# Transformer layer: two FFNs, memory, differential and gated linear attention mixers

A Trainium2 kernel in Tile, and a series of changes to it. Each change is traced through the code, then its result is given.

The kernel runs one layer over 288 tokens: a first FFN, a mixing stage of memory attention, differential attention and gated linear attention, then a second FFN and a final norm. Weights arrive in chunks on the sync queue and are split into high and low float32r halves. The tensor engine multiplies the chunks, while the vector and scalar engines normalise, exponentiate and move results between PSUM and SBUF. Side work is queued as steps in first-in, first-out threads (`t_main`, `t_mem`, `t_diff`, `t_gla`), which `side()` and `need(...)` interleave with the matrix products. Tiles of one tag share a fixed number of slots, and semaphores derived from the traced reads and writes order the engines.

## The inputs

The reference program's inputs, by name, type and shape:

~~~text
x_prompt: float32 [1, 256, 2048]
x_sample: float32 [1, 32, 2048]
mem_prompt: float32 [1, 256, 2048]
cache_diff_k: float32 [1, 1, 128, 4, 128]
cache_diff_v: float32 [1, 1, 128, 4, 128]
state_gla: float32 [1, 1, 4, 128, 256]
cache_mem_k: float32 [1, 1, 256, 4, 128]
cache_mem_v: float32 [1, 1, 256, 4, 128]
rel_bias_table: float32 [32, 4]
norm_ffn1: float32 [1, 2048]
w_ffn1_in: float32 [1, 2048, 11008]
w_ffn1_out: float32 [1, 5504, 2048]
norm_mix: float32 [1, 2048]
w_in: float32 [1, 2048, 5136]
w_gla_g2: float32 [1, 16, 512]
b_gla_g: float32 [1, 512]
gla_out_norm: float32 [1, 256]
diff_q_norm: float32 [1, 64]
diff_k_norm: float32 [1, 64]
diff_lambda: float32 [1, 4, 64]
diff_out_norm: float32 [1, 128]
mem_norm: float32 [1, 2048]
w_mem_kv: float32 [1, 2048, 1024]
mem_q_norm: float32 [1, 128]
mem_k_norm: float32 [1, 128]
w_o: float32 [1, 2048, 2048]
norm_ffn2: float32 [1, 2048]
w_ffn2_in: float32 [1, 2048, 11008]
w_ffn2_out: float32 [1, 5504, 2048]
norm_final: float32 [1, 2048]
~~~

## The kernel

This version passes the check below. Parts that the changes do not touch are left out, as marked.

~~~python
import math
from collections import deque
from contextlib import ExitStack
import concourse.bass as bass
import concourse.tile as tile
from concourse import mybir
from concourse.masks import make_identity
from concourse._compat import with_exitstack
F32 = mybir.dt.float32
F32R = mybir.dt.float32r
I32 = mybir.dt.int32
AF = mybir.ActivationFunctionType
ALU = mybir.AluOpType
AX = mybir.AxisListType
PSUM = bass.MemoryType.PSUM
DRAM = bass.MemoryType.DRAM
P = 128
NT = 288
D = 2048
KB = 16
NF = 43
EPS = 1e-6
NEG = -1e30
LAM0 = 0.8 - 0.6 * math.exp(-0.0)
TT = ((0, 128), (128, 128), (256, 32))
ACT_SET = "natural_log_exp_and_others"
C_GQ, C_GK, C_GV, C_GR, C_GLR, C_DQ, C_DK, C_DV, C_MQ = 0, 512, 1024, 2048, 3072, 3088, 3600, 4112, 4624
G_MEM, G_F1, G_MQ, G_MIX, G_F2, G_FIN, G_BG, G_GO, G_DO, G_DQ, G_N = 0, 16, 32, 33, 49, 65, 81, 85, 87, 88, 89
AHEAD = 3
# ... lines 30 to 38 left out
):
    nc = tc.nc
    pe, dve, act, sp = nc.tensor, nc.vector, nc.scalar, nc.sync
    def pool(name, bufs=1, **kw):
        return ctx.enter_context(tc.tile_pool(name=name, bufs=bufs, **kw))
# ... lines 44 to 53 left out
    def c4(name):
        return c4p.tile([P, 1024], F32, tag="c4", name=name)
    def s1(name):
        return ps1.tile([P, 512], F32, tag="s1", name=name)
    def s2(name):
        return ps2.tile([P, 2, 512], F32, tag="s2", name=name)
    def sm(name):
        return smp.tile([P, 32], F32, tag="sm", name=name)
    def sq2(name):
        return sqp.tile([P, 2, NT], F32, tag="sq", name=name)
    def mm(out, lhsT, rhs, start=True, stop=True):
        pe.matmul(out, lhsT, rhs, start=start, stop=stop)
    def tr(out, in_):
        k = in_.shape[0]
        pe.transpose(out, in_, ident[:k, :k])
    def tt(out, a, b, op):
        dve.tensor_tensor(out, a, b, op=op)
    def mul(out, a, b):
        dve.tensor_tensor(out, a, b, op=ALU.mult)
    def ts(out, a, s):
        dve.tensor_scalar(out, a, s, None, op0=ALU.mult)
    def stt(out, a, s, b, op0, op1):
        dve.scalar_tensor_tensor(out, a, s, b, op0=op0, op1=op1)
    def split(hi, lo, src):
        act.copy(hi, src)
        tt(lo, src, hi.bitcast(F32), ALU.subtract)
    def gscale(out, src, g):
        act.activation(out, src, AF.Copy, scale=g)
    def gsplit(hi, lo, src, g):
        gscale(hi, src, g)
        stt(lo, src, g, hi.bitcast(F32), ALU.mult, ALU.subtract)
    def exp_tables():
        act.preload_act_table_set(ACT_SET)
    chunks = []
    def add_group(w, r0, nks, cols, nc_):
        for nk in nks:
            chunks.append((w, r0, nk, cols, nc_))
            r0 += nk * P
    HALVES = ((0, 22), (22, 43))
    def kparts(n):
        return [4] * (n // 4) + ([n % 4] if n % 4 else [])
    def add_ffn(wi, wo):
        F = NF * P
# ... lines 97 to 108 left out
    MIX = [(k, c, g) for k, c, n in (("dq", C_DQ, 2), ("dk", C_DK, 2), ("mq", C_MQ, 2), ("dv", C_DV, 2),
# ... lines 110 to 125 left out
    def load_chunk(i):
        w, r0, nk, cols, nc_ = chunks[i]
        t = wsp.tile([P, 1024], F32, tag="ws", name=f"ws{i}")
        n = nc_ * len(cols)
        v = t[:, :nk * n].rearrange("p (k c) -> p k c", c=n)
        for j, c0 in enumerate(cols):
            sp.dma_start(v[:, :, j * nc_:(j + 1) * nc_],
                         w[r0:r0 + nk * P, c0:c0 + nc_].rearrange("(k p) c -> p k c", p=P))
        staged[i] = t
    def split_chunk(i):
        w, r0, nk, cols, nc_ = chunks[i]
        n = nc_ * len(cols)
        t = staged.pop(i)
        wh = wrp.tile([P, 1024], F32R, tag="wh", name=f"wh{i}")
        wl = wrp.tile([P, 1024], F32R, tag="wl", name=f"wl{i}")
        split(wh[:, :n * nk], wl[:, :n * nk], t[:, :n * nk])
        halved[i] = tuple(a[:, :nk * n].rearrange("p (k c) -> p k c", c=n) for a in (wh, wl))
    def loads_to(i):
        while nxt[0] <= min(i, len(chunks) - 1):
            load_chunk(nxt[0])
            nxt[0] += 1
    def splits_to(i):
        while nxt[1] <= min(i, len(chunks) - 1):
            split_chunk(nxt[1])
            nxt[1] += 1
    def consume():
        i = nxt[2]
        nxt[2] += 1
        a = AHEAD if i >= 6 else 2
        splits_to(i + a)
        loads_to(i + a + 3)
        return chunks[i][2], halved.pop(i)
    class Thread:
        def __init__(self, lag):
            self.q, self.lag, self.ready = deque(), lag, 0
        def add(self, fn, mark=None, lag=None, delay=1, after=None):
            if not self.q:
                self.ready = max(self.ready, nxt[2] + delay)
            self.q.append((fn, mark, self.lag if lag is None else lag, after))
        def can(self):
            return self.q and self.ready <= nxt[2] and (self.q[0][3] is None or self.q[0][3] in done)
        def step(self):
            fn, mark, lag, after = self.q.popleft()
            if after:
                need(after)
            fn()
            self.ready = nxt[2] + lag
            if mark:
                done.add(mark)
# ... lines 175 to 185 left out
    def side(most=2):
        for t in threads:
            if most and t.can():
                t.step()
                most -= 1
    def need(mark):
        while mark not in done:
            t = next(t for t in threads if any(x[1] == mark for x in t.q))
            t.step()
    def gemm(nchunk, xs, nblk=2):
        ps = psm.tile([P, 2, 512], F32, tag="m", name=f"m{nxt[2]}")
# ... lines 197 to 215 left out
    def open_ffn():
        st = ExitStack()
        fstack[0] = (st, st.enter_context(tc.tile_pool(name=f"h{nxt[2]}", bufs=1)),
                     st.enter_context(tc.tile_pool(name=f"ft{nxt[2]}", bufs=1)))
    def close_ffn():
        fstack[0][0].close()
    open_ffn()
    ft = fstack[0][2]
    gmem = ft.tile([16, P], F32, name="gmem")
    sp.dma_start(gmem, mem_norm.rearrange("o (r c) -> (o r) c", c=P))
    mems = {}
    def load_mem(j, parts=1):
        t = mems[j] = c4(f"mem{j}").rearrange("p (m c) -> p m c", c=512)
        src = mem_prompt[0, :, j * 512:(j + 1) * 512].rearrange("(m p) c -> p m c", p=P)
        n = 512 // parts
        for k in range(parts):
            cs = slice(k * n, (k + 1) * n)
            sp.dma_start(t[:, :, cs], src[:, :, cs])
            if parts > 1:
                loads_to(k)
# ... lines 236 to 239 left out
    def load_x(half, t):
        t0, n = TT[t]
        a = c4(f"x{half}{t}")
        src = x_prompt[0, t0:t0 + n] if t < 2 else x_sample[0]
        sp.dma_start(a[:n, :], src[:, half * 1024:(half + 1) * 1024])
        xtiles[half, t] = a
    garow = ft.tile([17, P], F32, name="garow")
    exp_tables()
    ident = const.tile([P, P], F32, name="ident")
    make_identity(nc, ident)
    ones = const.tile([P, P], F32, name="ones")
    dve.memset(ones, 1.0)
    x_res = const.tile([P, KB, NT], F32, name="x_res")
    uh = const.tile([P, KB, NT], F32R, name="uh")
    ul = const.tile([P, KB, NT], F32R, name="ul")
    acc = const.tile([P, NT], F32, name="acc")
    G = const.tile([P, G_N], F32, name="G")
    dkc = const.tile([P, 4, P], F32, name="dkc")
    dvc = const.tile([P, 512], F32, name="dvc")
    Bx = const.tile([P, 4, 384], F32, name="Bx")
    Bs = const.tile([P, 160], F32, name="Bs")
    lam = const.tile([P, 1], F32, name="lam")
    mkn = ft.tile([P, P], F32, name="mkn")
    gdk = const.tile([P, 64], F32, name="gdk")
    mats = const.tile([P, 544], F32, name="mats")
    bones, tri, smask = mats[:, 0:128], mats[:, 128:256], mats[:, 256:544]
    bcols = bones.rearrange("p (b c) -> p b c", c=64)[:, :, 0]
    def gcol(i):
        return G[:, i:i + 1]
    def rsq(out, src, n, rows=P, scale=1.0, tiles=None):
        w = src.shape[1]
        v, r, t = tiles or (sm(f"rs{k}")[:rows, :w] for k in range(3))
        dve.tensor_scalar(v, src, 1.0 / n, EPS, op0=ALU.mult, op1=ALU.add)
        act.activation(r, v, AF.Ln)
        act.activation(r, r, AF.Exp, scale=-0.5)
        mul(t, v, r)
        stt(t, t, -0.5 * scale, r, ALU.mult, ALU.mult)
        stt(out, t, 1.5 * scale, r, ALU.add, ALU.mult)
    def rsq_all(out, sums, v, n):
        ps = s1("sums")
        mm(ps[:, :NT], ones, sums)
        rsq(out, ps[:, :NT], n, tiles=(v, out, sums))
    T3 = (0, 128, 160)
    def tok_sums(ps, block):
        for t, t0 in enumerate(T3):
            mm(ps[:, t:t + 1], block[:, t0:t0 + P], ones[:, 0:1])
    fresh = [True]
    def prep_sq(i):
        sq = sq2("sq")
        act.activation(sq, x_res[:, 2 * i:2 * i + 2, :], AF.Square)
        if fresh[0]:
            tt(acc, sq[:, 0, :], sq[:, 1, :], ALU.add)
            fresh[0] = False
        else:
            for j in range(2):
                tt(acc, acc, sq[:, j, :], ALU.add)
    def prep_u(i, g0):
        for b in (2 * i, 2 * i + 1):
            gsplit(uh[:, b, :], ul[:, b, :], x_res[:, b, :], gcol(g0 + b))
    Rt = {}
    def later_R(name):
        def f():
            R = const.tile([P, NT], F32, tag="R", name=f"R_{name}")
            rsq_all(R, acc, sq2("rw")[:, 0, :], float(D))
            fresh[0] = True
            Rt[0] = R
        t_main.add(f, f"R_{name}")
    def Rb(n):
        return Rt[0].unsqueeze(1).to_broadcast([P, n, NT])
    hp = fstack[0][1]
    mTh = hp.tile([P, 22, NT], F32R, tag="hh", name="mTh").rearrange("p a t -> p (a t)")[:, :4096]
    mTl = hp.tile([P, 22, NT], F32R, tag="hl", name="mTl").rearrange("p a t -> p (a t)")[:, :4096]
# ... lines 312 to 316 left out
    tr(pt[:, :16], gmem)
    act.copy(G[:, :16], pt[:, :16])
    def mem_piece(i):
        j, q = divmod(i, 2)
        for k in range(2):
            kb = 2 * i + k
            ps = s1(f"mt{kb}")[:, :256]
            for m in range(2):
                tr(ps[:, m * P:(m + 1) * P], mems[j][:, m, (2 * q + k) * P:(2 * q + k + 1) * P])
            gsplit(mTh[:, kb, :], mTl[:, kb, :], ps, gcol(G_MEM + kb))
    def mem_squares(j):
        for m in range(2):
            act.activation(mems[j][:, m, :], mems[j][:, m, :], AF.Square, accum_out=mss[:, 4 * m + j:4 * m + j + 1])
    def gains_a():
        pt = s1("gT")
        tr(pt[:, :17], garow)
        act.copy(G[:, 16:33], pt[:, :17])
    def x_step(i):
        half, o = divmod(i, 4)
        ps = s2(f"xt{i}")
        for b in range(2):
            for t, (t0, n) in enumerate(TT):
                c = (2 * o + b) * P
                tr(ps[:, b, t0:t0 + n], xtiles[half, t][:n, c:c + P])
        act.copy(x_res[:, 2 * i:2 * i + 2, :], ps[:, :, :NT])
        prep_u(i, G_F1)
        prep_sq(i)
    mkT_p, mv_p = {}, {}
    def mem_group(g):
        ps = psm.tile([P, 2, 512], F32, tag="m", name=f"mm{g}")
# ... lines 347 to 354 left out
        for ci in range(8):
# ... lines 356 to 366 left out
            if g == 0:
# ... lines 368 to 379 left out
                if ci == 6:
                    t_main.add(gains_a)
                    for i in range(8):
                        t_main.add(lambda i=i: x_step(i), f"x{i}")
            if ci < 7:
                side()
        return ps
    def view(name):
        return c4(name).rearrange("p (m c) -> p m c", c=512)
    psk = mem_group(0)
    km = ft.tile([P, 2, 512], F32, tag="km", name="km")
    ks = sm("ks")
    km8 = km.rearrange("p m (h d) -> p (m h) d", d=P)
    def km_r():
        sp.dma_start(mkn, mem_k_norm.partition_broadcast(P))
        dve.reduce_sum(mrs[:, 0:2], mss[:, 0:8].rearrange("p (m j) -> p m j", j=4), axis=AX.X)
        rsq(mrs[:, 2:4], mrs[:, 0:2], float(D))
    def km_0():
        for m in range(2):
            ts(km[:, m, :], psk[:, m, :], mrs[:, 2 + m:3 + m])
    def km_a():
        s = ft.tile([P, 2, 512], F32, tag="kq", name="kq")
        act.activation(s, km, AF.Square)
        dve.reduce_sum(ks[:, 0:8], s.rearrange("p m (h d) -> p (m h) d", d=P), axis=AX.X)
        rsq(ks[:, 8:16], ks[:, 0:8], 128.0)
    def km_b():
        for j in range(8):
            stt(km8[:, j, :], km8[:, j, :], ks[:, 8 + j:9 + j], mkn, ALU.mult, ALU.mult)
        sp.dma_start(mem_k_prompt[0, 0].rearrange("(m p) h d -> p m (h d)", p=P), km)
    def km_c():
        mkT_p[0] = c4("mkT_p").rearrange("p (h m) -> p h m", m=256)
        for g in range(2):
            pv = s1(f"mkt{g}").rearrange("p (h m) -> p h m", m=256)
            for h in range(2):
                for m in range(2):
                    tr(pv[:, h, m * P:(m + 1) * P], km8[:, 4 * m + 2 * g + h, :])
            gscale(mkT_p[0][:, 2 * g:2 * g + 2, :], pv, gcol(G_MQ))
    side()
    t_mem.add(km_r, lag=3)
    t_mem.add(km_0)
    psv = mem_group(1)
    mv_p = view("mv_p")
    def mv_0():
        for m in range(2):
            ts(mv_p[:, m, :], psv[:, m, :], mrs[:, 2 + m:3 + m])
    def mv_1():
        sp.dma_start(mem_v_prompt[0, 0].rearrange("(m p) h d -> p m (h d)", p=P), mv_p)
    need("x7")
    mv_0()
    for f in (mv_1, km_a, km_b, km_c):
# ... lines 430 to 432 left out
    S = {}
    def lam_a():
        ld = S["ld"] = sq2("ld").rearrange("p a c -> p (a c)")[:, :256]
        sp.dma_start(ld, diff_lambda[0].rearrange("a d -> (a d)").unsqueeze(0).partition_broadcast(P))
        sp.dma_start(gdk, diff_k_norm.partition_broadcast(P))
        sp.dma_start(mats, c_mats[:, 128:672])
    def lam_b():
        l4 = S.pop("ld").rearrange("p (a b d) -> p a b d", a=2, b=2)
        pr = sq2("pr").rearrange("p a c -> p (a c)")[:, :128].rearrange("p (a d) -> p a d", d=64)
        mul(pr, l4[:, :, 0, :], l4[:, :, 1, :])
        lt = S["lt"] = sm("lt")
        dve.reduce_sum(lt[:, 0:2], pr, axis=AX.X)
        act.activation(lt[:, 2:4], lt[:, 0:2], AF.Exp)
        stt(lam, lt[:, 2:3], LAM0, lt[:, 3:4], ALU.add, ALU.subtract)
    def gains_b():
        a = S["grow"] = c4("grow")[:, :P]
        for r, n, src in ((G_MIX, 16, norm_mix), (G_F2, 16, norm_ffn2), (G_FIN, 16, norm_final), (G_BG, 4, b_gla_g),
                          (G_GO, 2, gla_out_norm), (G_DO, 1, diff_out_norm)):
            sp.dma_start(a[r - 33:r - 33 + n, :], src.rearrange("o (r c) -> (o r) c", c=P))
        for c in range(2):
            sp.dma_start(a[G_DQ - 33:G_DQ - 32, c * 64:(c + 1) * 64], diff_q_norm)
    def gains_c():
        pt = s1("gT")
        n = G_N - 33
        tr(pt[:, :n], S.pop("grow")[:n, :])
        act.copy(G[:, 33:], pt[:, :n])
        ts(gcol(G_DO), gcol(G_DO), 1.0 - LAM0)
    def mks_a():
        S["mks"] = view("mks")
        sp.dma_start(S["mks"], cache_mem_k[0, 0].rearrange("(m p) h d -> p m (h d)", p=P))
        S["mv_s"] = view("mv_s")
        sp.dma_start(S["mv_s"], cache_mem_v[0, 0].rearrange("(m p) h d -> p m (h d)", p=P))
    def mks_b(g):
        if g == 0:
            S["mkT_s"] = c4("mkT_s").rearrange("p (h m) -> p h m", m=256)
        pv = s1(f"mks{g}").rearrange("p (h m) -> p h m", m=256)
        for h in range(2):
            for m in range(2):
                tr(pv[:, h, m * P:(m + 1) * P], S["mks"][:, m, (2 * g + h) * P:(2 * g + h + 1) * P])
        gscale(S["mkT_s"][:, 2 * g:2 * g + 2, :], pv, gcol(G_MQ))
    def dks_a():
        S["dks"] = c4("dks")
        sp.dma_start(S["dks"][:, :512], cache_diff_k[0, 0].rearrange("p h d -> p (h d)"))
        sp.dma_start(dvc, cache_diff_v[0, 0].rearrange("p h d -> p (h d)"))
    def dks_b():
        pt_ = s1("dkst")
        for h in range(4):
            tr(pt_[:, h * P:(h + 1) * P], S["dks"][:, h * P:(h + 1) * P])
        gscale(dkc.rearrange("p h k -> p (h k)"), pt_, gcol(G_DQ))
    bias_d = dram.tile([4, 384], F32, name="bias_d")
    def bias_a():
        a = S["oh"] = c4("oh")
        sp.dma_start(a[:32, :384], c_onehot)
        sp.dma_start(a[:32, 384:388], rel_bias_table)
        sp.dma_start(a[:, 800:928], c_mats[:, 0:128])
    def bias_b():
        a = S["oh"]
        ps = s1("brow")
        mm(ps[:4, :384], a[:32, 384:388], a[:32, :384])
        act.copy(a[:4, 400:784], ps[:4, :384])
    def bias_c():
        sp.dma_start(bias_d, S["oh"][:4, 400:784])
    def bias_d_():
        a = S["hank"] = c4("hank").rearrange("p (h c) -> p h c", c=256)
        sp.dma_start(a, bass.AP(bias_d.tensor, bias_d.offset, [[1, P], [384, 4], [1, 256]]))
    def bias_e(g):
        pv = s1(f"bt{g}").rearrange("p (h c) -> p h c", c=256)
        for h in range(2):
            mm(pv[:, h, :], S["oh"][:, 800:928], S["hank"][:, 2 * g + h, :])
        act.copy(Bx[:, 2 * g:2 * g + 2, 128:384], pv)
    def bias_f():
        for h in range(4):
            sp.dma_start(Bs[32 * h:32 * h + 32, :], Bx[0:32, h, 128:288])
    def bias_g():
        dve.memset(Bx[0:64, :, 320:384], NEG)
        dve.tensor_copy(Bx[:, :, 0:128], Bx[:, :, 256:384])
    def wg2_a():
        S["wg2"] = c4("wg2")[:16, :512]
        sp.dma_start(S["wg2"], w_gla_g2[0])
    def s0_a():
        a = S["s0"] = c4("s0_s").rearrange("p (h e) -> p h e", e=256)
        sp.dma_start(a, state_gla[0, 0].rearrange("h d e -> d h e"))
    for f in (lam_a, lam_b, gains_b, gains_c, mks_a, lambda: mks_b(0), lambda: mks_b(1), dks_a, dks_b, bias_a, bias_b, bias_c, bias_d_,
              lambda: bias_e(0), lambda: bias_e(1), bias_f, bias_g):
        t_mem.add(f, lag=4)
    t_mem.add(wg2_a)
    t_mem.add(s0_a, "prep")
    def ffn(tag, mark, g_next, final=False):
        hp, fp = fstack[0][1], fstack[0][2]
        def ft(nm, bufs):
            return fp.tile([P, 2, NT], F32, tag=nm, bufs=bufs, name=f"{nm}_{tag}")
        def u(k):
            return uh[:, k, :], ul[:, k, :]
        for half, (a, b) in enumerate(HALVES):
            hh = hp.tile([P, 22, NT], F32R, tag="hh", name=f"hh{tag}{half}")
            hl = hp.tile([P, 22, NT], F32R, tag="hl", name=f"hl{tag}{half}")
            f = a
            while f < b:
                pair = f + 1 < b
                n = 2 if pair else 1
                ps = gemm(4, u)
                need(mark)
                gs = ft("gs", 1)[:, :n]
                sg = ft("sg", 2)[:, :n]
                mul(gs, ps[:, :n, :NT], Rb(n))
                act.activation(gs, gs, AF.Silu)
                mul(sg, gs, Rb(n))
                if pair:
                    side()
# ... lines 542 to 545 left out
                hm = ft("hm", 1)[:, :n]
                mul(hm, up, sg)
                split(hh[:, f - a:f - a + n, :], hl[:, f - a:f - a + n, :], hm)
                f += n
# ... lines 550 to 552 left out
            for g in range(8):
                ps = gemm(len(kparts(b - a)), lambda k: (hh[:, k, :], hl[:, k, :]))
                xs = x_res[:, 2 * g:2 * g + 2, :]
                if final and half == 1 and g == 7:
                    sq = sq2("sql")
                    last_sq.append(sq)
                    for j in range(2):
                        stt(xs[:, j, :], ps[:, j, :NT], 0.5, xs[:, j, :], ALU.mult, ALU.add)
                        act.activation(sq[:, j, :], xs[:, j, :], AF.Square)
                else:
                    stt(xs, ps[:, :, :NT], 0.5, xs, ALU.mult, ALU.add)
# ... lines 564 to 570 left out
    ffn("a", "R_ffn1", G_MIX)
    need("prep")
    close_ffn()
    mstack = ExitStack()
    t4p = mstack.enter_context(tc.tile_pool(name="t4p", bufs=8))
    mxp = mstack.enter_context(tc.tile_pool(name="mxp", bufs=1))
    tlp = mstack.enter_context(tc.tile_pool(name="tlp", bufs=2))
    ttp = mstack.enter_context(tc.tile_pool(name="ttp", bufs=3))
    def t4(name, dt=F32):
        return t4p.tile([P, 4, NT], dt, tag="t4", name=name)
    def tL(name):
        return tlp.tile([P, 768], F32, tag="tL", name=name)
    def tT(name):
        return ttp.tile([P, 512], F32, tag="tT", name=name)
    cdh = mxp.tile([P, 8, NT], F32R, name="cdh")
    cdl = mxp.tile([P, 8, NT], F32R, name="cdl")
    aTs = [mxp.tile([P, NT], F32, name=f"aT{i}") for i in range(2)]
    for a in aTs:
        dve.memset(a, 0.0)
    dec = mxp.tile([P, 4, 5], F32, name="dec")
    junk = mxp.tile([P, P], F32, name="junk")
    glr = mxp.tile([16, NT], F32, name="glr")
    rsm = mxp.tile([P, 9], F32, name="rsm")
    rsd = mxp.tile([P, 18], F32, name="rsd")
    osum = mxp.tile([P, 18], F32, name="osum")
    M = {}
    MS = 128 ** -0.5
    def head_sums(thread, key, rhs, n, w, out, scale):
        st = {}
        def a(g):
            if g == 0:
                st["sq"] = {}
            sq = st["sq"][g] = sq2("hsq")
            act.activation(sq, M[key][:, 2 * g:2 * g + 2, :], AF.Square)
        def b():
            ps = s1(f"hs_{key}")
            for g in range(2):
                for j in range(2):
                    h = 2 * g + j
                    for t in range(2):
                        c = (t * 4 + h) * w
                        mm(ps[:, c:c + w], st["sq"][g][:, j, t * P:(t + 1) * P], rhs)
                    mm(ps[32 * h:32 * h + 32, 8 * w:9 * w], st["sq"][g][:, j, 256:288], rhs)
            rsq(out, ps[:, 0:9 * w], n, scale=scale)
        thread.add(lambda: (a(0), a(1)))
        thread.add(b)
    def mem_a(i):
# ... lines 618 to 628 left out
    def mem_e(i):
# ... lines 630 to 633 left out
        m = st["m"] = sm("mx")
        dve.reduce_max(m[:, 0:n], sv, axis=AX.X)
        stt(m[:, 2:2 + n], m[:, 0:n], -1.0, rs, ALU.mult, ALU.mult)
        for q in range(n):
            act.activation(p[:, q, :], sv[:, q, :], AF.Exp, bias=m[:, 2 + q:3 + q], scale=rs[:, q:q + 1],
                           accum_out=m[:, 4 + q:5 + q])
    def mem_n(i):
        st = M["mem", i]
        m, p = st["m"], st["p"]
        n = p.shape[1]
        dve.reciprocal(m[:, 6:6 + n], m[:, 4:4 + n])
        for q in range(n):
            ts(p[:, q, :], p[:, q, :], m[:, 6 + q:7 + q])
    def mem_b(i):
# ... lines 648 to 654 left out
        pT = tT("mpTs")[:, :256 * n]
        act.copy(pT, pt_)
        st["pT"] = pT.rearrange("p (b q) -> p b q", b=2)
    def mem_c(i):
# ... lines 659 to 670 left out
    DS = 64 ** -0.5
    def dk_a(t):
# ... lines 673 to 675 left out
        for h in range(4):
            tr(ps[:n, h * P:(h + 1) * P], M["dk"][:, h, t0:t0 + n])
        sq = tT("dkq")
        act.activation(sq[:n, :], ps[:n, :], AF.Square)
        s = sm("dks")
        dve.reduce_sum(s[:n, 0:8], sq[:n, :].rearrange("p (g d) -> p g d", d=64), axis=AX.X)
        rsq(s[:n, 8:16], s[:n, 0:8], 64.0, rows=n)
        o = st["o"] = tT("dko")
        ov = o[:n, :].rearrange("p (g d) -> p g d", d=64)
        mul(ov, ps[:n, :].rearrange("p (g d) -> p g d", d=64), s[:n, 8:16].unsqueeze(2).to_broadcast([n, 8, 64]))
        mul(ov, ov, gdk[:n, :].unsqueeze(1).to_broadcast([n, 8, 64]))
    def dk_b(t):
        t0, n = TT[t]
# ... lines 689 to 695 left out
    def dv_a(t):
        t0, n = TT[t]
        if t == 0:
            M["dvt"] = mxp.tile([P, 3, 512], F32, tag="tk", name="dvt")
        ps = s1("dvt")
        for h in range(4):
            tr(ps[:n, h * P:(h + 1) * P], M["dv"][:, h, t0:t0 + n])
        act.copy(M["dvt"][:n, t, :], ps[:n, :])
    def dv_out():
        sp.dma_start(diff_v_prompt[0, 0].rearrange("(t p) h d -> p t (h d)", p=P), M["dvt"][:, 0:2, :])
        sp.dma_start(diff_v_sample[0, 0].rearrange("p h d -> p (h d)"), M["dvt"][:32, 2, :])
    SEG_P, SEG_S = ((0, 128), (128, 384)), ((0, 160),)
    def diff_a(i):
        st = M["diff", i] = {}
        q, k = M["dq"], M["dk"]
        ps = st["s"] = s2("dsc")
# ... lines 712 to 721 left out
    def diff_s(i):
        st = M["diff", i]
        ps = st["s"]
        L = st["L"] = tL("dL")[:, :768 if i < 4 else 320].rearrange("p (c k) -> p c k", c=2)
# ... lines 726 to 730 left out
        for j, (c0, c1) in enumerate(segs):
            for c in range(2):
                k = j * 8 + i * 2 + c if i < 4 else 16 + c
                stt(L[:, c, c0:c1], ps[:, c, c0:c1], rsd[:, k:k + 1], bias[:, c0:c1], ALU.mult, ALU.add)
            dve.reduce_max(mv[:, :, j:j + 1], L[:, :, c0:c1], axis=AX.X)
        ts(m[:, 4:4 + 2 * ns], m[:, 0:2 * ns], -1.0)
    def diff_e(i):
        st = M["diff", i]
        L, m, segs = st["L"], st["m"], SEG_P if i < 4 else SEG_S
        ns = len(segs)
# ... lines 741 to 745 left out
    def diff_n(i):
        st = M["diff", i]
        L, m, segs = st["L"], st["m"], SEG_P if i < 4 else SEG_S
        ns = len(segs)
        dve.reciprocal(m[:, 12:12 + 2 * ns], m[:, 8:8 + 2 * ns])
        ts(m[:, 12 + ns:12 + 2 * ns], m[:, 12 + ns:12 + 2 * ns], lam[:, 0:1])
        for j, (c0, c1) in enumerate(segs):
            ts(L[:, 1, c0:c1], L[:, 1, c0:c1], m[:, 12 + ns + j:13 + ns + j])
            stt(L[:, 0, c0:c1], L[:, 0, c0:c1], m[:, 12 + j:13 + j], L[:, 1, c0:c1], ALU.mult, ALU.subtract)
    def diff_b(i):
        st = M["diff", i]
        a = st["L"][:, 0, :]
        pt_ = s1("daT")
        aT = tT("daTs")
        if i < 4:
            for j in range(3):
                tr(pt_[:, j * P:(j + 1) * P], a[:, j * P:(j + 1) * P])
            act.copy(aT[:, :384], pt_[:, :384])
        else:
            tr(pt_[:, 0:128], a[:, 0:128])
            tr(pt_[:32, 128:256], a[:, 128:160])
            act.copy(aT[:, :128], pt_[:, :128])
            act.copy(aT[:32, 128:256], pt_[:32, 128:256])
        st["aT"] = aT
    def diff_c(i):
        aT = M.pop(("diff", i))["aT"]
        dvt = M["dvt"]
        ps = s1("do").rearrange("p (t d) -> p t d", d=P)
# ... lines 774 to 789 left out
        for t, j in enumerate(js):
            act.copy(od[:, j, :], ps[:, t, :])
            act.activation(junk, ps[:, t, :], AF.Square, accum_out=osum[:, j:j + 1])
    def od_a():
        od = M["od"]
        rsq(osum[:, 9:18], osum[:, 0:9], 128.0)
        mul(od, od, osum[:, 9:18].unsqueeze(2).to_broadcast([P, 9, P]))
    def od_b(g):
        od = M["od"]
# ... lines 799 to 809 left out
    def gla_z(hp_):
# ... lines 811 to 816 left out
        for j in range(2):
            h = 2 * hp_ + j
            dve.tensor_scalar(M["GB"][:, h, :], ps[:, j, :NT], gcol(G_BG + h), None, op0=ALU.add)
    def gla_g1():
        s, gb = t4("S"), M["GB"]
        M["S"] = s
        act.activation(s, gb, AF.Abs)
        act.activation(s, s, AF.Exp, scale=-1.0)
    def gla_g2():
        s, gb = M["S"], M["GB"]
        act.activation(s, s, AF.Ln, bias=1.0)
        stt(gb, gb, 0.0, s, ALU.min, ALU.subtract)
    def gla_g3():
        s, gb = M["S"], M["GB"]
        for h in range(4):
            dve.tensor_tensor_scan(s[:, h, :], smask, gb[:, h, :], 0.0, op0=ALU.mult, op1=ALU.add)
        act.activation(gb, s, AF.Exp, scale=1.0 / 16.0)
    def gla_g4():
        gb = M["GB"]
        dve.tensor_copy(dec[:, :, 0:4], gb[:, :, 0:256].rearrange("p h (c t) -> p h c t", t=64)[:, :, :, 63])
        dve.tensor_copy(dec[:, :, 4:5], gb[:, :, 287:288])
    def gla_k1(g):
        s = M["S"][:, 2 * g:2 * g + 2, :]
        e = M["E3", g] = sq2("E3")
        for h in range(2):
            b = s[:, h, 0:256].rearrange("p (c t) -> p c t", t=64)
            tt(e[:, h, 0:256].rearrange("p (c t) -> p c t", t=64),
               b[:, :, 63:64].to_broadcast([P, 4, 64]), b, ALU.subtract)
        tt(e[:, :, 256:288], s[:, :, 287:288].to_broadcast([P, 2, 32]), s[:, :, 256:288], ALU.subtract)
        act.activation(e, e, AF.Exp, scale=1.0 / 16.0)
        act.activation(s, s, AF.Exp, scale=-1.0 / 16.0)
    def gla_k2(g):
        s, k = M["S"][:, 2 * g:2 * g + 2, :], M["gk"][:, 2 * g:2 * g + 2, :]
        mul(s, s, k)
        mul(k, k, M.pop(("E3", g)))
    def gla_kdt(t):
        t0, n = TT[t]
        if t == 0:
            M["kdt"] = mxp.tile([P, 3, 512], F32, tag="tk", name="kdt")
        ps = s1("kdt")
        for h in range(4):
            tr(ps[:n, h * P:(h + 1) * P], M["gk"][:, h, t0:t0 + n])
        act.copy(M["kdt"][:n, t, :], ps[:n, :])
    def gla_v(h):
        raw = M.pop(("gv", h))
        hs = slice(h * 256, (h + 1) * 256)
        ps = s1("gvt")
        for t in range(2):
            for b in range(2):
                tr(ps[:, t * 256 + b * P:t * 256 + (b + 1) * P], raw[:, b, t * P:(t + 1) * P])
        for t in range(2):
            act.copy(M["gvt"][t][:, hs], ps[:, t * 256:(t + 1) * 256])
        ps = s1("gvts")
        for b in range(2):
            tr(ps[:32, b * P:(b + 1) * P], raw[:, b, 256:288])
        act.copy(M["gvt"][2][:32, hs], ps[:32, :256])
    def gla_A(h):
        ke, qe = M["S"], M["GB"]
        ps = s1("gA")
        for t, (t0, n) in enumerate(TT):
            mm(ps[:n, t0:t0 + n], ke[:, h, t0:t0 + n], qe[:, h, t0:t0 + n])
        aT = aTs[h % 2]
        for t in range(2):
            ts_ = slice(t * P, (t + 1) * P)
            dve.copy_predicated(aT[:, ts_], tri.bitcast(I32), ps[:, ts_])
        dve.copy_predicated(aT[:32, 256:288], tri[:32, 0:32].bitcast(I32), ps[:32, 256:288])
        kdt, gvt = M["kdt"], M["gvt"]
        pe_ = s1("gKe")
        for c in (0, 2):
            mm(pe_[:, 128 * c:128 * c + 256], kdt[0:64, c // 2, h * P:(h + 1) * P],
               gvt[c // 2][0:64, h * 256:(h + 1) * 256])
        st = M["st", h] = c4("st").rearrange("p (c e) -> p c e", e=256)
        act.copy(st[:, 0, :], pe_[:, 0:256])
        act.copy(st[:, 2, :], pe_[:, 256:512])
    def gla_B(h):
        st = M["st", h]
        kdt, gvt = M["kdt"], M["gvt"]
        pb = s2("gKo")
        po, pS = pb[:, 0, :], pb[:, 1, :]
        for c in (1, 3):
            mm(po[:, 128 * (c - 1):128 * (c - 1) + 256], kdt[64:128, c // 2, h * P:(h + 1) * P],
               gvt[c // 2][64:128, h * 256:(h + 1) * 256])
        mm(pS[:, :256], kdt[0:32, 2, h * P:(h + 1) * P], gvt[2][0:32, h * 256:(h + 1) * 256])
        stt(st[:, 1, :], st[:, 0, :], dec[:, h, 1:2], po[:, 0:256], ALU.mult, ALU.add)
        stt(st[:, 2, :], st[:, 1, :], dec[:, h, 2:3], st[:, 2, :], ALU.mult, ALU.add)
        stt(st[:, 3, :], st[:, 2, :], dec[:, h, 3:4], po[:, 256:512], ALU.mult, ALU.add)
        ss = M["ss", h] = tT("gss")
        stt(ss[:, :256], S["s0"][:, h, :], dec[:, h, 4:5], pS[:, :256], ALU.mult, ALU.add)
    def gla_C(h):
        st = M.pop(("st", h))
        aT, qe, gvt, s0 = aTs[h % 2], M["GB"], M["gvt"], S["s0"]
        sp.dma_start(gla_state_prompt[0, 0, h], st[:, 3, :])
        sp.dma_start(gla_state_sample[0, 0, h], M.pop(("ss", h))[:, :256])
        ps = s2("go")
        for b in range(2):
            vs = slice(h * 256 + b * P, h * 256 + (b + 1) * P)
            es = slice(b * P, (b + 1) * P)
            mm(ps[:, b, 0:128], gvt[0][:, vs], aT[:, 0:128], True, False)
            mm(ps[:, b, 64:128], st[:, 0, es], qe[:, h, 64:128], False, True)
            mm(ps[:, b, 128:256], gvt[1][:, vs], aT[:, 128:256], True, False)
            mm(ps[:, b, 128:192], st[:, 1, es], qe[:, h, 128:192], False, False)
            mm(ps[:, b, 192:256], st[:, 2, es], qe[:, h, 192:256], False, True)
            mm(ps[:, b, 256:288], gvt[2][0:32, vs], aT[0:32, 256:288], True, False)
            mm(ps[:, b, 256:288], s0[:, h, es], qe[:, h, 256:288], False, True)
        if h % 2 == 0:
            M["O", h // 2] = t4("O")
        O = M["O", h // 2][:, 2 * (h % 2):2 * (h % 2) + 2, :]
        dve.tensor_copy(O, ps[:, :, :NT])
        sq = M["gsq", h] = sq2("gsq")
        act.activation(sq, O, AF.Square)
    def silu_r():
        for r in M["sgr"]:
            act.activation(r, r, AF.Silu)
        exp_tables()
    def gla_D(h):
        sq = M.pop(("gsq", h))
        tt(sq[:, 0, :], sq[:, 0, :], sq[:, 1, :], ALU.add)
        O = M["O", h // 2][:, 2 * (h % 2):2 * (h % 2) + 2, :]
        mul(O, O, M["sgr"][h // 2][:, 2 * (h % 2):2 * (h % 2) + 2, :])
        r = M["gr", h] = tT("gr")[:, :NT]
        rsq_all(r, sq[:, 0, :], sq[:, 1, :], 256.0)
    def gla_E(h):
        r = M.pop(("gr", h))
        if h % 2 == 0:
            M["cat", h // 2] = (t4("gch", F32R), t4("gcl", F32R))
        for b in range(2):
            o = M["O", h // 2][:, 2 * (h % 2) + b, :]
            stt(o, o, gcol(G_GO + b), r, ALU.mult, ALU.mult)
        js = slice(2 * (h % 2), 2 * (h % 2) + 2)
        ch, cl = M["cat", h // 2]
        split(ch[:, js, :], cl[:, js, :], M["O", h // 2][:, js, :])
    later_R("mix")
    def u(k):
        return uh[:, k, :], ul[:, k, :]
    for kind, c0, g in MIX:
        if kind == "glr":
            ps = psm.tile([P, 2, 512], F32, tag="m", name="mglr")
            nk, (wh, wl) = consume()
            for j in range(nk):
                o = ps[:16, 0, :NT]
                mm(o, wh[:, j, :], uh[:, j, :], j == 0, False)
                mm(o, wh[:, j, :], ul[:, j, :], False, False)
                mm(o, wl[:, j, :], uh[:, j, :], False, j == nk - 1)
            mul(glr, ps[:16, 0, :NT], Rt[0][:16, :])
            for f in (lambda: gla_z(0), lambda: gla_z(1), gla_g1, gla_g2):
                t_gla.add(f)
            t_gla.add(gla_g3, "E1")
            t_gla.add(gla_g4)
            side()
            continue
        ps = gemm(4, u)
        need("R_mix")
        pv = ps[:, :, :NT]
        if kind in ("mq", "dq", "dk", "dv", "gk"):
            if g == 0:
                M[kind] = t4(kind)
            mul(M[kind][:, 2 * g:2 * g + 2, :], pv, Rb(2))
        if kind == "gr":
            if g % 2 == 0:
                M.setdefault("sgr", []).append(t4("sgr"))
            raw = M["sgr"][g // 2][:, 2 * (g % 2):2 * (g % 2) + 2, :]
            mul(raw, pv, Rb(2))
        elif kind == "gk" and g == 1:
            for j in range(2):
                t_gla.add(lambda j=j: gla_k1(j))
                t_gla.add(lambda j=j: gla_k2(j), lag=1)
        elif kind == "mq" and g == 1:
            head_sums(t_mem, "mq", ones[:, 0:1], 128.0, 1, rsm, MS)
            t_mem.pipe([[(mem_a, 0), (mem_c, 2), (mem_b, 1), (mem_e, 0)], [(mem_n, 0)]], 5, "mem", lags=(1, 2))
        elif kind == "dq" and g == 1:
            head_sums(t_diff, "dq", bcols, 64.0, 2, rsd, DS)
        elif kind == "dk" and g == 1:
            t_diff.pipe([[(dk_b, 1), (dk_a, 0)]], 3)
        elif kind == "dv" and g == 1:
            for t in range(3):
                t_diff.add(lambda t=t: dv_a(t), lag=1)
            t_diff.pipe([[(diff_a, 0), (diff_c, 2), (diff_b, 1), (diff_s, 0)], [(diff_e, 0)], [(diff_n, 0)]], 5,
                        lags=(1, 1, 2))
            t_diff.add(dv_out, lag=1)
            t_diff.add(od_a)
            for k in range(3):
                t_diff.add(lambda k=k: od_b(k), "diff" if k == 2 else None, lag=1)
        elif kind == "gq":
            need("E1")
            raw = sq2("gqraw")
            mul(raw, pv, Rb(2))
            qe = M["GB"][:, 2 * g:2 * g + 2, :]
            stt(qe, raw, 128 ** -0.5, qe, ALU.mult, ALU.mult)
        elif kind == "gv":
            if g == 0:
                need("mem")
                M["gvt"] = [c4(f"gvt{t}") for t in range(3)]
            raw = M["gv", g] = sq2("gvraw")
            mul(raw, pv, Rb(2))
            t_gla.add(lambda g=g: gla_v(g), lag=1)
            if g == 0:
                for t in range(3):
                    t_gla.add(lambda t=t: gla_kdt(t), lag=1, after="diff")
                t_gla.add(silu_r, lag=0)
            def f1(g=g):
                gla_A(g)
                if g:
                    gla_D(g - 1)
            def f2(g=g):
                if g:
                    gla_E(g - 1)
                gla_B(g)
            t_gla.add(f1, lag=1)
            t_gla.add(f2, lag=1)
            t_gla.add(lambda g=g: gla_C(g), lag=1)
            if g == 3:
                t_gla.add(lambda: gla_D(3), delay=2)
                t_gla.add(lambda: gla_E(3), "gla")
        side()
    for half in range(2):
        if half == 1:
            need("gla")
        for g in range(8):
            if half == 0:
                ps = gemm(2, lambda k: (cdh[:, k, :], cdl[:, k, :]))
            else:
                ps = gemm(2, lambda k: tuple(a[:, k % 4, :] for a in M["cat", k // 4]))
            xs = x_res[:, 2 * g:2 * g + 2, :]
            tt(xs, xs, ps[:, :, :NT], ALU.add)
            if half == 1:
                prep_sq(g)
                prep_u(g, G_F2)
            side()
    mstack.close()
    later_R("ffn2")
    open_ffn()
    Y = {}
    last_sq = []
    def final_pair(g):
        if not Y:
            for t in range(3):
                for hf in range(2):
                    Y[t, hf] = c4(f"y{t}{hf}")
        xp = x_res[:, 2 * g:2 * g + 2, :]
        xg = fstack[0][2].tile([P, 2, NT], F32, tag="sg", bufs=2, name="xg")
        for b in range(2):
            ts(xg[:, b, :], xp[:, b, :], gcol(G_FIN + 2 * g + b))
        if g < 7:
            prep_sq(g)
        hf, c0 = divmod(g * 256, 1024)
        def f():
            ps = s1("yt")
            for t in range(2):
                for b in range(2):
                    tr(ps[:, t * 256 + b * P:t * 256 + (b + 1) * P], xg[:, b, t * P:(t + 1) * P])
            for t in range(2):
                act.copy(Y[t, hf][:, c0:c0 + 256], ps[:, t * 256:(t + 1) * 256])
            ps = s1("yts")
            for b in range(2):
                tr(ps[:, b * P:(b + 1) * P], xg[:, b, 160:288])
            act.copy(Y[2, hf][96:128, c0:c0 + 256], ps[96:128, :256])
        t_main.add(f, f"y{g}", delay=2)
        if g == 6:
            def f7():
                ps = s1("yss0")
                tok_sums(ps, acc)
                act.copy(yr[:, 4:7], ps[:, 0:3])
            t_main.add(f7)
    yr = sm("yr")
    ffn("b", "R_ffn2", None, final=True)
    ps = s1("yss")
    for j in range(2):
        for t, t0 in enumerate(T3):
            mm(ps[:, 4 * j + t:4 * j + t + 1], last_sq[0][:, j, t0:t0 + P], ones[:, 0:1])
    tt(yr[:, 8:11], ps[:, 0:3], yr[:, 4:7], ALU.add)
    tt(yr[:, 8:11], ps[:, 4:7], yr[:, 8:11], ALU.add)
    rsq(yr[:, 0:3], yr[:, 8:11], float(D))
    need("y7")
    for k, (hf, t, parts) in enumerate(((0, 0, 2), (0, 1, 1), (0, 2, 1), (1, 2, 1), (1, 0, 1), (1, 1, 1))):
        rows = slice(0, P) if t < 2 else slice(96, P)
# ... lines 1092 to 1101 left out
_INS = ['x_prompt', 'x_sample', 'mem_prompt', 'cache_diff_k', 'cache_diff_v', 'state_gla', 'cache_mem_k',
# ... lines 1103 to 1105 left out
_OUTS = [(1, 256, 2048), (1, 32, 2048), (1, 1, 256, 4, 128), (1, 1, 256, 4, 128), (1, 1, 4, 128, 256),
         (1, 1, 256, 4, 128), (1, 1, 256, 4, 128), (1, 1, 32, 4, 128), (1, 1, 32, 4, 128), (1, 1, 4, 128, 256)]
def _bucket(rel):
    n = abs(rel)
    b = n
    if n >= 8:
        b = 8 + sum(n >= e for e in (12, 16, 23, 32, 46, 64, 91))
    return b + (16 if rel > 0 else 0)
# ... lines 1114 to 1128 left out
def kernel(**inputs):
# ... lines 1130 to 1137 left out
    for name, a in given + list(zip(("c_mats", "c_onehot"), _consts())):
        arrays[f"in_{name}_dram"] = a
        args.append(nc.dram_tensor(f"in_{name}_dram", a.shape, _mybir.dt.from_np(a.dtype), kind="ExternalInput").ap())
    for i, shape in enumerate(_OUTS):
        args.append(nc.dram_tensor(f"out_{i}_dram", shape, _mybir.dt.float32, kind="ExternalOutput").ap())
# ... lines 1143 to 1148 left out
~~~

## The check

Each version is built for the chip and then run in the instruction-level simulator with its race detector on. The run must end, and the outputs must be finite and agree with the reference within bounds. A version can fail by a data race (a PSUM bank conflict among them), a semaphore race, a deadlock, NaN or inf, wrong values, a read of memory that it has not written, or a refusal by the build. The simulator fills memory that was never written with NaN and refuses most reads of bytes that still belong to an earlier tile. Tile gives a tile its slot at its first write; tiles of one tag take their slots in the order in which the code first writes them, while other ready work may be reordered; a deadlock over slots is found when the kernel is built.

## Change 1, to the kernel above

~~~diff
--- before.py
+++ after.py
@@ -1005,24 +1005,25 @@
         elif kind == "gv":
             if g == 0:
                 need("mem")
+                need("diff")
                 M["gvt"] = [c4(f"gvt{t}") for t in range(3)]
-            raw = M["gv", g] = sq2("gvraw")
+            raw = M["gv", g] = tL("gvraw")[:, :2 * NT].rearrange("p (b t) -> p b t", t=NT)
             mul(raw, pv, Rb(2))
-            t_gla.add(lambda g=g: gla_v(g), lag=1)
+            def f0(g=g):
+                if g:
+                    gla_D(g - 1)
+                gla_v(g)
+            def f1(g=g):
+                gla_A(g)
+                if g:
+                    gla_E(g - 1)
+            t_gla.add(f0, lag=1)
             if g == 0:
                 for t in range(3):
                     t_gla.add(lambda t=t: gla_kdt(t), lag=1, after="diff")
                 t_gla.add(silu_r, lag=0)
-            def f1(g=g):
-                gla_A(g)
-                if g:
-                    gla_D(g - 1)
-            def f2(g=g):
-                if g:
-                    gla_E(g - 1)
-                gla_B(g)
             t_gla.add(f1, lag=1)
-            t_gla.add(f2, lag=1)
+            t_gla.add(lambda g=g: gla_B(g), lag=1)
             t_gla.add(lambda g=g: gla_C(g), lag=1)
             if g == 3:
                 t_gla.add(lambda: gla_D(3), delay=2)
~~~

The change puts `gvraw` in a `tL` tile instead of an `sq2` tile, adds `need("diff")` before the first one, and regroups `gla_D`, `gla_E` and `gla_B` among the `t_gla` steps. Two things are to be checked: whether each `tL` slot's earlier readers, in `diff_*` or `gla_v`, are issued before `gvraw` reuses it, and whether `gla_D(g - 1)` follows `gla_C(g - 1)` and `silu_r`.

`tlp` has `bufs=2`, and a `tL` tile is 768 floats wide; `gvraw` takes `2 * NT` = 576 of them as `[P, 2, NT]`, the shape `gla_v` indexes. `diff_s` fills the same tag with `dL`. `need("diff")` steps `t_diff` until the last `od_b` sets the mark, so `diff_n` and `diff_b` are traced before the first `mul(raw, pv, Rb(2))`. From head 2 on, head g waits for the slot that `gla_v(g - 2)` reads. That read is traced before head g's `mul(raw, pv, Rb(2))`, and none of the `t_gla` steps ahead of it writes a `tL` tile or needs a later `gvraw`. Each `gsq` is also consumed by `gla_D(h)` before `gla_C(h + 1)` asks for the next. Every wait ends.

`Thread.add` appends and `step` uses `popleft`. For g = 0 the order is `f0`, three `gla_kdt`, `silu_r`, `f1`, `gla_B`, `gla_C`; `f0` of g = 1 comes after all of them. So `gla_D(g - 1)` finds `M["gsq", g - 1]`, a finished `O` and activated `sgr`, and `gla_E(g - 1)` in `f1` finds `M["gr", g - 1]`.

Verdict: it passes the check.

Result: the version passed the check.

## Change 2, on top of change 1

This one passes the check and is taken as given; a later change starts from it.

~~~diff
--- before.py
+++ after.py
@@ -923,18 +923,18 @@
         O = M["O", h // 2][:, 2 * (h % 2):2 * (h % 2) + 2, :]
         dve.tensor_copy(O, ps[:, :, :NT])
         sq = M["gsq", h] = sq2("gsq")
-        act.activation(sq, O, AF.Square)
+        act.activation(sq, ps[:, :, :NT], AF.Square)
+        tt(sq[:, 0, :], sq[:, 0, :], sq[:, 1, :], ALU.add)
     def silu_r():
         for r in M["sgr"]:
             act.activation(r, r, AF.Silu)
         exp_tables()
     def gla_D(h):
         sq = M.pop(("gsq", h))
-        tt(sq[:, 0, :], sq[:, 0, :], sq[:, 1, :], ALU.add)
         O = M["O", h // 2][:, 2 * (h % 2):2 * (h % 2) + 2, :]
-        mul(O, O, M["sgr"][h // 2][:, 2 * (h % 2):2 * (h % 2) + 2, :])
         r = M["gr", h] = tT("gr")[:, :NT]
         rsq_all(r, sq[:, 0, :], sq[:, 1, :], 256.0)
+        mul(O, O, M["sgr"][h // 2][:, 2 * (h % 2):2 * (h % 2) + 2, :])
     def gla_E(h):
         r = M.pop(("gr", h))
         if h % 2 == 0:
@@ -1005,14 +1005,13 @@
         elif kind == "gv":
             if g == 0:
                 need("mem")
-                need("diff")
                 M["gvt"] = [c4(f"gvt{t}") for t in range(3)]
-            raw = M["gv", g] = tL("gvraw")[:, :2 * NT].rearrange("p (b t) -> p b t", t=NT)
+            raw = M["gv", g] = sq2("gvraw")
             mul(raw, pv, Rb(2))
             def f0(g=g):
+                gla_v(g)
                 if g:
                     gla_D(g - 1)
-                gla_v(g)
             def f1(g=g):
                 gla_A(g)
                 if g:
~~~

## Change 3, on top of change 1

~~~diff
--- before.py
+++ after.py
@@ -921,20 +921,20 @@
         if h % 2 == 0:
             M["O", h // 2] = t4("O")
         O = M["O", h // 2][:, 2 * (h % 2):2 * (h % 2) + 2, :]
-        dve.tensor_copy(O, ps[:, :, :NT])
         sq = M["gsq", h] = sq2("gsq")
-        act.activation(sq, O, AF.Square)
+        act.activation(sq, ps[:, :, :NT], AF.Square)
+        act.copy(O, ps[:, :, :NT])
+        tt(sq[:, 0, :], sq[:, 0, :], sq[:, 1, :], ALU.add)
     def silu_r():
         for r in M["sgr"]:
             act.activation(r, r, AF.Silu)
         exp_tables()
     def gla_D(h):
         sq = M.pop(("gsq", h))
-        tt(sq[:, 0, :], sq[:, 0, :], sq[:, 1, :], ALU.add)
         O = M["O", h // 2][:, 2 * (h % 2):2 * (h % 2) + 2, :]
-        mul(O, O, M["sgr"][h // 2][:, 2 * (h % 2):2 * (h % 2) + 2, :])
         r = M["gr", h] = tT("gr")[:, :NT]
         rsq_all(r, sq[:, 0, :], sq[:, 1, :], 256.0)
+        mul(O, O, M["sgr"][h // 2][:, 2 * (h % 2):2 * (h % 2) + 2, :])
     def gla_E(h):
         r = M.pop(("gr", h))
         if h % 2 == 0:
~~~

The change makes `gla_C` square straight from `ps`, copy `O` on the scalar engine and add the halves of `sq`, while `gla_D` multiplies by `sgr` after `rsq_all`. Two things are to be checked: whether `sq[:, 0, :]` holds both halves' squares, counted once, when `rsq_all` reads it, and whether `O` carries the `sgr` factor before `gla_E` scales and splits it.

`Square` reads `ps[:, :, :NT]` and fills both halves of `sq`. The `tt` that follows in `gla_C` puts half 0 plus half 1 into `sq[:, 0, :]`, and `gla_D` no longer holds an add. `gla_D(g - 1)` stands in `f0` of head g, queued behind `gla_C(g - 1)`, so `mm(ps[:, :NT], ones, sums)` reads a sum in which each half occurs once. Only after that product does `rsq` write `v`, which is `sq[:, 1, :]`, and `t`, which is `sums` itself.

`act.copy(O, ps[:, :, :NT])` stores the unscaled result. `ps` is written by no line after the matrix products, and its two readers both run on the scalar engine, so the copy and the squares see the same values. In `gla_D` the product with `sgr` now follows `rsq_all`, which touches `r`, `sq` and its own PSUM tile but never `O`. `gla_E(g - 1)` is in `f1`, one queue step later; for head 3 it is appended after `gla_D(3)`. The `stt` by gain and `r`, then `split`, therefore read an `O` that carries the factor once.

Verdict: it passes the check.

Result: the version passed the check.

## Change 4, to the kernel above

~~~diff
--- before.py
+++ after.py
@@ -921,20 +921,20 @@
         if h % 2 == 0:
             M["O", h // 2] = t4("O")
         O = M["O", h // 2][:, 2 * (h % 2):2 * (h % 2) + 2, :]
-        dve.tensor_copy(O, ps[:, :, :NT])
         sq = M["gsq", h] = sq2("gsq")
-        act.activation(sq, O, AF.Square)
+        act.activation(sq, ps[:, :, :NT], AF.Square)
+        act.copy(O, ps[:, :, :NT])
+        tt(sq[:, 0, :], sq[:, 0, :], sq[:, 1, :], ALU.add)
     def silu_r():
         for r in M["sgr"]:
             act.activation(r, r, AF.Silu)
         exp_tables()
     def gla_D(h):
         sq = M.pop(("gsq", h))
-        tt(sq[:, 0, :], sq[:, 0, :], sq[:, 1, :], ALU.add)
         O = M["O", h // 2][:, 2 * (h % 2):2 * (h % 2) + 2, :]
-        mul(O, O, M["sgr"][h // 2][:, 2 * (h % 2):2 * (h % 2) + 2, :])
         r = M["gr", h] = tT("gr")[:, :NT]
         rsq_all(r, sq[:, 0, :], sq[:, 1, :], 256.0)
+        mul(O, O, M["sgr"][h // 2][:, 2 * (h % 2):2 * (h % 2) + 2, :])
     def gla_E(h):
         r = M.pop(("gr", h))
         if h % 2 == 0:
~~~

The change squares `ps` directly in `gla_C`, copies it to `O` with `act.copy`, sums the halves of `sq` there, and defers the `sgr` multiplication in `gla_D` until after `rsq_all`. Two things are to be checked: whether `O` holds the `sgr` product before `gla_E(g - 1)` in `f2` reads it, and whether `sq[:, 0, :]` contains each half once before `rsq_all` reuses `sq[:, 1, :]`.

`f1` of head g calls `gla_A(g)` and then `gla_D(g - 1)`; `f2`, queued next, opens with `gla_E(g - 1)`. In `gla_D` the line `mul(O, O, M["sgr"]...)` now comes last, after `rsq_all`, which reads and writes no part of `O`. It is still inside `f1`, so the `stt` on `o` in `gla_E` depends on the finished product. `O` itself comes from `act.copy` of `ps`, unscaled.

`Square` fills both halves of `sq` from `ps`, and the `tt` in `gla_C` adds half 1 into half 0. That is the only add, since `gla_D` lost its own. `rsq_all` sums half 0 on the tensor engine, and only then does `rsq` use half 1 as `v`.

`gvraw` and `gsq` share the tag `sq`. `gsq` is still first written by `Square` in `gla_C`, and the queue steps and lags are untouched, so the first-write order stands. `ps` is now held until `Square` has its slot, but `gla_v`, the reader that frees a `gvraw`, uses `s1` tiles and needs no `s2` slot.

Verdict: it passes the check.

Result: the version passed the check.

## Change 5, on top of change 2

~~~diff
--- before.py
+++ after.py
@@ -923,8 +923,7 @@
         O = M["O", h // 2][:, 2 * (h % 2):2 * (h % 2) + 2, :]
         dve.tensor_copy(O, ps[:, :, :NT])
         sq = M["gsq", h] = sq2("gsq")
-        act.activation(sq, ps[:, :, :NT], AF.Square)
-        tt(sq[:, 0, :], sq[:, 0, :], sq[:, 1, :], ALU.add)
+        act.activation(sq, O, AF.Square)
     def silu_r():
         for r in M["sgr"]:
             act.activation(r, r, AF.Silu)
~~~

The change makes the `Square` in `gla_C` read `O` rather than `ps` and deletes the `tt` add of the two halves of `sq` that followed it. Two things are to be checked: whether `Square` reads `O` before `gla_D` multiplies it by `sgr`, and whether `sq[:, 0, :]` holds the sum of both halves when `rsq_all` takes it as `sums`.

`dve.tensor_copy(O, ps[:, :, :NT])` stands before the `Square`, so the scalar engine's read of `O` is a tracked read after that write. The next write to this part of `O` is `mul(O, O, M["sgr"]...)` in `gla_D`, a later step of the `t_gla` queue, and it waits for the earlier read. `Square` therefore sees the unscaled values, the same numbers as in `ps`.

`sq` is `[P, 2, NT]`: half 0 has the squares of the head's first 128 channels, half 1 those of the other 128. The deleted `tt` was the only line that joined them. In the version it starts from, `gla_D` pops `sq` and goes straight to `rsq_all(r, sq[:, 0, :], sq[:, 1, :], 256.0)`.

There `mm(ps[:, :NT], ones, sums)` sums half 0 over 128 partitions, and half 1 is handed over as scratch `v`, overwritten by `rsq` without being read. So 128 squares are divided by 256. With halves of equal size the mean square is half its value and `r` is about 1.41 times too large. `gla_E` applies it to `O`, which reaches `x_res` and the token outputs.

Verdict: it gives wrong values.

Result: the version gave wrong values.

~~~text
output 0 (1, 256, 2048): relative error 2.185e-01 (under 2e-2 is asked for); farthest at (0, 224, 1370): -5.410684108734131 for 3.6666719913482666
output 1 (1, 32, 2048): relative error 2.146e-01 (under 2e-2 is asked for); farthest at (0, 10, 66): 12.665489196777344 for 5.026061058044434
output 2 (1, 1, 256, 4, 128): relative error 9.961e-07 (under 2e-2 is asked for); farthest at (0, 0, 245, 1, 70): -1.4790446758270264 for -1.4790308475494385
output 3 (1, 1, 256, 4, 128): relative error 9.898e-07 (under 2e-2 is asked for); farthest at (0, 0, 237, 3, 69): 1.059043288230896 for 1.059038758277893
output 4 (1, 1, 4, 128, 256): relative error 2.768e-06 (under 2e-2 is asked for); farthest at (0, 0, 0, 114, 99): -7.74189567565918 for -7.741957664489746
[cut]
~~~

## Change 6, on top of change 4

~~~diff
--- before.py
+++ after.py
@@ -921,9 +921,9 @@
         if h % 2 == 0:
             M["O", h // 2] = t4("O")
         O = M["O", h // 2][:, 2 * (h % 2):2 * (h % 2) + 2, :]
+        dve.tensor_copy(O, ps[:, :, :NT])
         sq = M["gsq", h] = sq2("gsq")
         act.activation(sq, ps[:, :, :NT], AF.Square)
-        act.copy(O, ps[:, :, :NT])
         tt(sq[:, 0, :], sq[:, 0, :], sq[:, 1, :], ALU.add)
     def silu_r():
         for r in M["sgr"]:
~~~

The change replaces the `act.copy` of `ps` into `O` by a `dve.tensor_copy` placed before the `Square`, which still reads `ps`. Two things are to be checked: whether the vector and scalar engines' reads of the `go` banks are kept apart and both end before the slot is rewritten, and whether `sq[:, 0, :]` still receives `sq[:, 1, :]` once before `rsq_all`.

`go` is an `s2` tile of `[P, 2, 512]` floats, two PSUM banks of 2 KiB. `dve.tensor_copy(O, ps[:, :, :NT])` and the `Square` each read both banks, now from two engines. The Trainium skill, on its page "PSUM — Partial Sum Buffer", counts even two reads by different engines in one bank and quadrant as a collision. The generated dependencies are kept per bank within a tile, so the two reads are serialised. The slot's release depends on every accessor of the tile, so the first write of the `s2` tile that takes this slot next waits for both. No line writes `ps` between them, so `O` and `sq` come from the same values.

`sq` is untouched by the copy. After `Square` fills both halves, the `tt` in `gla_C` adds `sq[:, 1, :]` into `sq[:, 0, :]`. `gla_D` of the version it starts from has no add; it calls `rsq_all`, whose `mm` reads half 0 before `rsq` overwrites half 1. Each half is counted once. `gsq` also keeps its place among the first writes of tag `sq`.

Verdict: it passes the check.

Result: the version passed the check.
